# Transformer trunk with latent, sliding-window and stick-breaking attention and pooling

A Trainium2 kernel in Tile, and a series of changes to it. Each change is traced through the code, then its result is given.

The kernel runs two layers of latent and sliding-window attention, then a block of stick-breaking attention with meta tokens and windowed pooling, and normalises the result. Each projection is a matrix product on TensorE, mostly through `gemm`, whose F32 operands are split into `hi` and `lo` F32R parts, three matmuls per product, accumulating in "mm" PSUM tiles; `plan()` queues the weight tiles in `wq`, and `next_w` loads them ahead through the `wp` pool. Attention heads are Python generators in `side`; `step_side` advances the first two between weight units, and they use "at" PSUM tiles. Nearly all SBUF data lives in one tag "s" of NSLOT slots, while VectorE, ScalarE and GpSimd do the norms, gates and softmax work. The waits for a tile's data are derived from the accesses to it in code order, and a tile takes its slot at its first write.

## The inputs

The reference program's inputs, by name, type and shape:

~~~text
x: float32 [1, 512, 2048]
attn_norm_g: float32 [2, 2048]
w_in: float32 [2, 2048, 4032]
swa_sinks: float32 [2, 16]
q_a_norm_g: float32 [2, 384]
kv_a_norm_g: float32 [2, 256]
w_q_b: float32 [2, 384, 1536]
w_kv_b: float32 [2, 256, 2048]
w_out: float32 [2, 2048, 2048]
final_norm_g: float32 [2048]
meta_tokens_2: float32 [16, 2048]
norm_gain_2: float32 [1, 2048]
w_in_2: float32 [1, 2048, 10240]
pool_w_2: float32 [1, 4, 256, 256]
pool_scale_2: float32 [1, 1024]
w_attn_up_2: float32 [1, 1024, 2048]
w_pool_up_2: float32 [1, 1024, 2048]
w_out_2: float32 [1, 2048, 2048]
final_gain_2: float32 [2048]
~~~

## The kernel

This version passes the check below.

~~~python
import math
from collections import deque
from contextlib import ExitStack
import numpy as np
import concourse.bass as bass
import concourse.tile as tile
from concourse import mybir
from concourse.masks import make_identity
from concourse._compat import with_exitstack
F32 = mybir.dt.float32
F32R = mybir.dt.float32r
AF = mybir.ActivationFunctionType
ALU = mybir.AluOpType
AX = mybir.AxisListType
P = 128
S = 512
NB = S // P
DM = 2048
NC = DM // P
DEPTH = 2
EPS = 1e-6
NEG = -1e30
NM = 16
W = S + NM
HW_ = W // 2
NPAIR = 8
NHEAD = 8
SB = 8
MLA_SCALE = 192.0 ** -0.5
SB_SCALE = 128.0 ** -0.5
SLOPES = [2.0 ** (-8.0 * (h + 1) / 16.0) for h in range(16)]
POOL_W = (2, 4, 8, 16)
NSLOT = 77
WCOLS = 1024
V_ATTN_G = 0
V_QA_G = V_ATTN_G + DEPTH * NC
V_KV_G = V_QA_G + DEPTH * 3
V_FIN1 = V_KV_G + DEPTH * 2
V_NORM2 = V_FIN1 + NC
V_PSC = V_NORM2 + NC
V_FIN2 = V_PSC + 8
V_SINK = V_FIN2 + NC
V_N = V_SINK + DEPTH * 16
C_COS = 0
C_SIN = C_COS + S
C_DELTA = C_SIN + S
C_DIAG = C_DELTA + 256
C_MASKB = C_DIAG + P
C_NTRI = C_MASKB + S
C_NTRIM = C_NTRI + P
C_NONE = C_NTRIM + P
C_WIN = C_NONE + P
C_ROWM = C_WIN + 240
C_N = C_ROWM + 8
@with_exitstack
def trunk_kernel(ctx, tc, xT, w_in, w_qkv, w_out, w_in2, w_pool, w_aup, w_pup, w_out2, metaT, vec, cst, outT):
    nc = tc.nc
    const = ctx.enter_context(tc.tile_pool(name="const", bufs=1))
    slots = ctx.enter_context(tc.tile_pool(name="slots", bufs=NSLOT))
    wp = ctx.enter_context(tc.tile_pool(name="wp", bufs=2))
    small = ctx.enter_context(tc.tile_pool(name="small", bufs=4))
    psum = ctx.enter_context(tc.tile_pool(name="psum", bufs=1, space=bass.MemoryType.PSUM))
    nc.scalar.preload_act_table_set("natural_log_exp_and_others")
    def slot(name, dt=F32, cols=S):
        t = slots.tile([P, W], dt, tag="s", name=name)
        return t[:, :cols]
    def ps_mm(name, cols=S):
        return psum.tile([P, S], F32, tag="mm", name=name, bufs=3)[:, :cols]
    def ps_at(name, cols=S):
        return psum.tile([P, S], F32, tag="at", name=name, bufs=5)[:, :cols]
    def f32(t):
        return t.bitcast(F32)
    def tt(out, a, b, op):
        nc.vector.tensor_tensor(out, a, b, op)
    def stt(out, a, s, b, op0, op1):
        nc.vector.scalar_tensor_tensor(out, a, s, b, op0, op1)
    def act(out, x, func, bias=0.0, scale=1.0, accum_out=None):
        if accum_out is None:
            nc.scalar.activation(out, x, func, bias=bias, scale=scale)
        else:
            nc.scalar.activation(out, x, func, bias=bias, scale=scale, accum_out=accum_out)
    def split(src, name, cols=S, hi=None, lo=None):
        if hi is None:
            hi = slot(name + "h", F32R, cols)
            lo = slot(name + "l", F32R, cols)
        nc.scalar.copy(hi, src)
        tt(lo, src, f32(hi), ALU.subtract)
        return hi, lo
    def mm3(out, ah, al, bh, bl, start, stop):
        nc.tensor.matmul(out, ah, bh, start=start, stop=False)
        nc.tensor.matmul(out, ah, bl, start=False, stop=False)
        nc.tensor.matmul(out, al, bh, start=False, stop=stop)
    vecs = const.tile([P, V_N], F32, name="vecs")
    nc.sync.dma_start(vecs, vec)
    ident = const.tile([P, P], F32, name="ident")
    make_identity(nc, ident)
    ones = const.tile([P, P], F32, name="ones")
    nc.vector.memset(ones, 1.0)
    def vcol(i):
        return vecs[:, i:i + 1]
    wq = deque()
    wready = deque()
    def load_w():
        src, n = wq.popleft()
        raw = wp.tile([P, WCOLS], F32, tag="wr", name="wr", bufs=3)[:, :n]
        hi = wp.tile([P, WCOLS], F32R, tag="wh", name="wh")[:, :n]
        lo = wp.tile([P, WCOLS], F32R, tag="wl", name="wl")[:, :n]
        nc.sync.dma_start(raw, src)
        nc.scalar.copy(hi, raw)
        tt(lo, raw, f32(hi), ALU.subtract)
        wready.append((hi, lo))
    def next_w():
        while len(wready) < 2 and wq:
            load_w()
        return wready.popleft()
    def gemm(nu, nk, rhs, wide=False):
        if wide:
            ps = [ps_mm("mmA", HW_), ps_mm("mmB", HW_)]
            cuts = [slice(0, HW_), slice(HW_, W)]
        else:
            ps = [ps_mm("mm")]
            cuts = None
        n = nu * nk
        for u in range(nu):
            wh, wl = next_w()
            for h in range(len(ps)):
                for k in range(nk):
                    c = u * nk + k
                    bh, bl = rhs(c)
                    if wide:
                        bh, bl = bh[:, cuts[h]], bl[:, cuts[h]]
                    elif bh.shape[1] == W:
                        bh, bl = bh[:, NM:W], bl[:, NM:W]
                    sl = slice(k * P, (k + 1) * P)
                    mm3(ps[h], wh[:, sl], wl[:, sl], bh, bl, c == 0, c == n - 1)
            yield None
        yield ps if wide else ps[0]
    side = deque()
    def step_side(n=1):
        for _ in range(n):
            for g in list(side)[:2]:
                try:
                    next(g)
                except StopIteration:
                    side.remove(g)
    def flush_side():
        while side:
            step_side()
    def run_gemm(nu, nk, rhs, wide=False, steps=1):
        res = None
        for r in gemm(nu, nk, rhs, wide):
            if r is None:
                step_side(steps)
            else:
                res = r
        return res
    def rsqrt_of(out, msum, inv_d, n):
        m = slot("rs_m", F32, n)
        t = slot("rs_t", F32, n)
        nc.vector.tensor_scalar(m, msum, inv_d, EPS, op0=ALU.mult, op1=ALU.add)
        act(t, m, AF.Ln)
        act(out, t, AF.Exp, scale=-0.5)
        stt(t, out, -0.5, out, ALU.mult, ALU.mult)
        tt(t, t, m, ALU.mult)
        stt(out, t, 1.5, out, ALU.add, ALU.mult)
    def colsum(acc, n=S):
        ps = ps_at("csum", n)
        nc.tensor.matmul(ps, ones, acc, start=True, stop=True)
        return ps
    class SumSq:
        def __init__(self, name, cols=S):
            self.acc = None
            self.name = name
            self.cols = cols
        def add(self, x, n=None):
            q = slot(self.name + "q", F32, self.cols)
            act(q, x, AF.Square)
            if self.acc is None:
                self.acc = q
            else:
                nc.gpsimd.tensor_tensor(self.acc, self.acc, q, ALU.add)
    def gate_sigmoid(g, name):
        a = slot(name + "a")
        act(a, g, AF.Abs)
        act(a, a, AF.Exp, scale=-1.0)
        act(a, a, AF.Ln, bias=1.0)
        stt(a, g, 0.0, a, ALU.min, ALU.subtract)
        act(a, a, AF.Exp)
        return a
    def gate_silu(ps, r, name):
        g = slot(name + "g")
        tt(g, ps, r, ALU.mult)
        a = gate_sigmoid(g, name)
        tt(g, g, a, ALU.mult)
        return g
    cos_t = slot("cos_t")
    sin_t = slot("sin_t")
    delta_t = slot("delta_t", F32, 256)
    diag_raw = slot("diag_raw", F32, P)
    diag_r = slot("diag_r", F32R, P)
    ident_r = const.tile([P, P], F32R, name="ident_r")
    nc.vector.tensor_copy(ident_r, ident)
    def load_consts1():
        nc.sync.dma_start(cos_t, cst[:, C_COS:C_COS + S])
        nc.sync.dma_start(sin_t, cst[:, C_SIN:C_SIN + S])
        nc.sync.dma_start(delta_t, cst[:, C_DELTA:C_DELTA + 256])
        nc.sync.dma_start(diag_raw, cst[:, C_DIAG:C_DIAG + P])
        nc.vector.tensor_copy(diag_r, diag_raw)
    xd = [tc.dram_tile([P, NC, S], F32, name=f"xd{i}") for i in range(2)]
    def split_g(x, g, name):
        hi = slot(name + "h", F32R)
        lo = slot(name + "l", F32R)
        nc.scalar.mul(hi, x, g)
        stt(lo, x, g, f32(hi), ALU.mult, ALU.subtract)
        return hi, lo
    def swa_prep(kf, vf):
        kz = []
        for kv in range(2):
            h = slot(f"kz{kv}h", F32R)
            l = slot(f"kz{kv}l", F32R)
            on = slice(kv * 64, kv * 64 + 64)
            off = slice(64 - kv * 64, 128 - kv * 64)
            nc.gpsimd.memset(f32(h[off]), 0.0)
            nc.gpsimd.memset(f32(l[off]), 0.0)
            split(kf[on], "", hi=h[on], lo=l[on])
            kz.append((h, l))
        tp = ps_at("vtp")
        for b in range(NB):
            nc.tensor.transpose(tp[:, b * P:(b + 1) * P], vf[:, b * P:(b + 1) * P], ident)
        tv = tp.rearrange("p (b c) -> p b c", c=P)
        vz = []
        for kv in range(2):
            h = slot(f"vz{kv}h", F32R)
            l = slot(f"vz{kv}l", F32R)
            hv = h.rearrange("p (b c) -> p b c", c=P)
            lv = l.rearrange("p (b c) -> p b c", c=P)
            on = slice(kv * 64, kv * 64 + 64)
            off = slice(64 - kv * 64, 128 - kv * 64)
            nc.gpsimd.memset(f32(hv[:, :, off]), 0.0)
            nc.gpsimd.memset(f32(lv[:, :, off]), 0.0)
            split(tv[:, :, on], "", hi=hv[:, :, on], lo=lv[:, :, on])
            vz.append((h, l))
        return kz, vz
    def swa_pair(i, qps, r, kz, vz, nsink, gate, ydst):
        qf = slot("qf")
        stt(qf, qps, 0.125, r, ALU.mult, ALU.mult)
        qh, ql = split(qf, "q")
        yield
        nm = small.tile([P, 8], F32, tag="nm", name="nm")
        rs = small.tile([P, 8], F32, tag="rs", name="rs")
        es = small.tile([P, 8], F32, tag="es", name="es")
        pts = []
        for b in range(NB):
            sc = ps_at("sc")
            for kv in range(2):
                kh, kl = kz[kv]
                lo_k = max(b - 1, 0) * P
                dst = sc[:, kv * 256 + (P if b == 0 else 0):kv * 256 + 256]
                qs = slice(b * P, (b + 1) * P)
                ks = slice(lo_k, (b + 1) * P)
                mm3(dst, qh[:, qs], ql[:, qs], kh[:, ks], kl[:, ks], True, True)
            pt = slot("p")
            c0 = P if b == 0 else 0
            for kv in range(2):
                stt(pt[:, kv * 256 + c0:kv * 256 + 256], delta_t[:, c0:256], -SLOPES[kv * 8 + i],
                    sc[:, kv * 256 + c0:kv * 256 + 256], ALU.mult, ALU.add)
            pv = pt.rearrange("p (h k) -> p h k", k=256)[:, :, c0:256]
            nb = nm[:, 2 * b:2 * b + 2]
            nc.vector.tensor_reduce(nb, pv, AX.X, ALU.max, negate=True)
            tt(nb, nb, nsink[:, 2 * i:2 * i + 2], ALU.min)
            for kv in range(2):
                j = 2 * b + kv
                act(pv[:, kv, :], pv[:, kv, :], AF.Exp, bias=nm[:, j:j + 1], accum_out=rs[:, j:j + 1])
            pts.append(pt)
            yield
        for b in range(NB):
            tt(es[:, 2 * b:2 * b + 2], nm[:, 2 * b:2 * b + 2], nsink[:, 2 * i:2 * i + 2], ALU.subtract)
        act(es, es, AF.Exp)
        tt(rs, rs, es, ALU.add)
        nc.vector.reciprocal(rs, rs)
        for b in range(NB):
            c0 = P if b == 0 else 0
            for kv in range(2):
                j = 2 * b + kv
                v = pts[b][:, kv * 256 + c0:kv * 256 + 256]
                nc.vector.tensor_scalar(v, v, rs[:, j:j + 1], None, op0=ALU.mult)
        yield
        o = ps_at("o")
        first = True
        for j in (0, 2, 1, 3):
            nq = 2 if j < 3 else 1
            tp = ps_at("tp")
            th = slot("pTh", F32R)
            tl = slot("pTl", F32R)
            for kv in range(2):
                for a in range(nq):
                    src = pts[j + a][:, kv * 256 + (1 - a) * P:kv * 256 + (2 - a) * P]
                    nc.tensor.transpose(tp[:, (kv * nq + a) * P:(kv * nq + a + 1) * P], src, ident)
            n = 2 * nq * P
            split(tp[:, :n], "", hi=th[:, :n], lo=tl[:, :n])
            dst = o[:, j * P:(j + nq) * P]
            js = slice(j * P, (j + 1) * P)
            for kv in range(2):
                vh, vl = vz[kv]
                cs = slice(kv * nq * P, (kv + 1) * nq * P)
                mm3(dst, vh[:, js], vl[:, js], th[:, cs], tl[:, cs], first, j == 3 and kv == 1)
                first = False
            yield
        while ("a", i) not in gate:
            yield
        y = slot("ya")
        tt(y, o, gate.pop(("a", i)), ALU.mult)
        ydst[8 + i] = y
    def lora_norm(pss, gcol, name):
        sq = SumSq(name + "s")
        for t in pss:
            sq.add(t)
        cs = colsum(sq.acc)
        rc = slot(name + "r")
        rsqrt_of(rc, cs, 1.0 / (len(pss) * P), S)
        out = []
        for k, t in enumerate(pss):
            tt(t, t, rc, ALU.mult)
            out.append(split_g(t, vcol(gcol + k), f"{name}{k}"))
        return out
    def rope_of(ps, name):
        a = slot(name + "a")
        b = slot(name + "b")
        tt(a, ps, cos_t, ALU.mult)
        for q in range(4):
            src = slice(32 * q, 32 * q + 32)
            d = 32 * (q ^ 1)
            tt(b[d:d + 32], ps[src], sin_t[src], ALU.mult)
        tt(a, a, b, ALU.add)
        return a
    def mla_proj(cqn, ckvn):
        res = {}
        wh, wl = next_w()
        for hh in range(2):
            ps = ps_mm("qn")
            for k in range(3):
                sl = slice(hh * 384 + k * P, hh * 384 + (k + 1) * P)
                mm3(ps, wh[:, sl], wl[:, sl], *cqn[k], k == 0, k == 2)
            res["qn", hh] = split(ps, f"qn{hh}")
        kn_w = [(wh[:, 768:1024], wl[:, 768:1024])]
        ps = ps_mm("kn")
        for k in range(2):
            sl = slice(k * P, (k + 1) * P)
            mm3(ps, kn_w[0][0][:, sl], kn_w[0][1][:, sl], *ckvn[k], k == 0, k == 1)
        res["kn", 0] = split(ps, "kn0")
        step_side()
        wh, wl = next_w()
        ps = ps_mm("qr")
        for k in range(3):
            sl = slice(k * P, (k + 1) * P)
            mm3(ps, wh[:, sl], wl[:, sl], *cqn[k], k == 0, k == 2)
        qr = rope_of(ps, "qr")
        for hh in range(2):
            t = slot(f"qrs{hh}", F32R)
            on = slice(64 * hh, 64 * hh + 64)
            off = slice(64 - 64 * hh, 128 - 64 * hh)
            split(qr[on], "", hi=t[on], lo=t[off])
            res["qr", hh] = t
        ps = ps_mm("kn")
        for k in range(2):
            sl = slice(384 + k * P, 384 + (k + 1) * P)
            mm3(ps, wh[:, sl], wl[:, sl], *ckvn[k], k == 0, k == 1)
        res["kn", 1] = split(ps, "kn1")
        wh, wl = next_w()
        for bb in range(2):
            ps = ps_mm("v")
            for b2 in range(2):
                b = bb * 2 + b2
                ts = slice(b * P, (b + 1) * P)
                for k in range(2):
                    ch, cl = ckvn[k]
                    sl = slice(k * 256, (k + 1) * 256)
                    dst = ps[:, b2 * 256:(b2 + 1) * 256]
                    mm3(dst, ch[:, ts], cl[:, ts], wh[:, sl], wl[:, sl], k == 0, k == 1)
            res["v", bb] = split(ps, f"v{bb}")
        step_side()
        return res
    def mla_head(h, pr, kr, gate, ydst):
        hh = h % 2
        qh, ql = pr["qn", hh]
        kh, kl = pr["kn", hh]
        qr = pr["qr", hh]
        krh, krl = kr
        yield
        nm = small.tile([P, 4], F32, tag="nm4", name="nm4")
        rs = small.tile([P, 4], F32, tag="rs4", name="rs4")
        pts = []
        for i in range(NB):
            n = (i + 1) * P
            sc = ps_at("msc")
            qs = slice(i * P, n)
            nc.tensor.matmul(sc[:, :n], qh[:, qs], kh[:, :n], start=True, stop=False)
            nc.tensor.matmul(sc[:, :n], qh[:, qs], kl[:, :n], start=False, stop=False)
            nc.tensor.matmul(sc[:, :n], ql[:, qs], kh[:, :n], start=False, stop=False)
            nc.tensor.matmul(sc[:, :n], qr[:, qs], krh[:, :n], start=False, stop=False)
            nc.tensor.matmul(sc[:, i * P:n], ident_r, diag_r, start=False, stop=False)
            nc.tensor.matmul(sc[:, :n], qr[:, qs], krl[:, :n], start=False, stop=True)
            p = slot("mp")
            nc.vector.tensor_reduce(nm[:, i:i + 1], sc[:, :n], AX.X, ALU.max, negate=True)
            nc.vector.tensor_scalar(nm[:, i:i + 1], nm[:, i:i + 1], MLA_SCALE, None, op0=ALU.mult)
            act(p[:, :n], sc[:, :n], AF.Exp, bias=nm[:, i:i + 1], scale=MLA_SCALE, accum_out=rs[:, i:i + 1])
            nc.vector.reciprocal(rs[:, i:i + 1], rs[:, i:i + 1])
            nc.vector.tensor_scalar(p[:, :n], p[:, :n], rs[:, i:i + 1], None, op0=ALU.mult)
            pts.append(p)
            yield
        o = ps_at("mo")
        for js in ((0,), (1, 3), (2,)):
            tp = ps_at("mtp")
            off = 0
            offs = {}
            for j in js:
                offs[j] = off
                for i in range(j, NB):
                    nc.tensor.transpose(tp[:, off:off + P], pts[i][:, j * P:(j + 1) * P], ident)
                    off += P
            th = slot("mTh", F32R)
            tl = slot("mTl", F32R)
            split(tp[:, :off], "", hi=th[:, :off], lo=tl[:, :off])
            for j in js:
                vh, vl = pr["v", j // 2]
                vs = slice((j % 2) * 256 + hh * P, (j % 2) * 256 + hh * P + P)
                cs = slice(offs[j], offs[j] + (NB - j) * P)
                mm3(o[:, j * P:], vh[:, vs], vl[:, vs], th[:, cs], tl[:, cs], j == 0, j == 2)
            yield
        y = slot("yb")
        tt(y, o, gate, ALU.mult)
        ydst[h] = y
    seq1 = [("cq", 0), ("cq", 1), ("cq", 2), ("ckv", 0), ("ckv", 1), ("kr", 0)]
    for p in range(4):
        seq1 += [("gb", 2 * p), ("gb", 2 * p + 1), ("p", p)]
    seq1 += [("ka", 0), ("va", 0), ("qa", 0)]
    for i in range(1, NPAIR):
        seq1 += [("qa", i), ("ga", i - 1)]
    seq1 += [("ga", NPAIR - 1)]
    seq2 = []
    for hd in range(SB):
        seq2 += [("k", hd), ("q", hd), ("v", hd), ("ga", hd)]
    for g in range(4):
        seq2 += [("u", 2 * g), ("u", 2 * g + 1), ("gp", 2 * g), ("gp", 2 * g + 1), ("pw", g)]
    for j in range(NC):
        seq2 += [("ma", j), ("mp", j), ("au", j), ("pu", j)]
    def plan():
        for lay in range(DEPTH):
            t = 0
            for kind, i in seq1:
                if kind == "p":
                    wq.append((w_qkv[lay, i, :, 0:1024], 1024))
                    wq.append((w_qkv[lay, i, :, 1024:1664], 640))
                    wq.append((w_qkv[lay, i, :, 1664:2176], 512))
                else:
                    for u in range(2):
                        wq.append((w_in[lay, t, u], WCOLS))
                    t += 1
            for j in range(NC):
                for u in range(2):
                    wq.append((w_out[lay, j, u], WCOLS))
        t = 0
        for kind, i in seq2:
            if kind == "pw":
                wq.append((w_pool[i], 512))
            elif kind == "au":
                wq.append((w_aup[i], WCOLS))
            elif kind == "pu":
                wq.append((w_pup[i], WCOLS))
            else:
                for u in range(2):
                    wq.append((w_in2[t, u], WCOLS))
                t += 1
        for j in range(NC):
            for u in range(2):
                wq.append((w_out2[j, u], WCOLS))
    plan()
    def layer(lay, h, r, x_src, x_dst):
        nsink = small.tile([P, 16], F32, tag="nsink", name="nsink", bufs=2)
        nc.vector.tensor_scalar(nsink, vecs[:, V_SINK + 16 * lay:V_SINK + 16 * lay + 16], -1.0, None, op0=ALU.mult)
        def scaled(name):
            ps = run_gemm(2, 8, hget)
            t = slot(name)
            tt(t, ps, r, ALU.mult)
            return t
        hget = lambda c: h[c]
        y = [None] * NC
        gate = {}
        cq, ckv = [], []
        cqn = ckvn = kr = kz = vz = ka = None
        for kind, i in seq1:
            if kind == "cq":
                cq.append(scaled("cq"))
                if i == 2:
                    cqn = lora_norm(cq, V_QA_G + 3 * lay, "cqn")
            elif kind == "ckv":
                ckv.append(scaled("ckv"))
                if i == 1:
                    ckvn = lora_norm(ckv, V_KV_G + 2 * lay, "ckvn")
            elif kind == "kr":
                krf = scaled("krf")
                kr = split(rope_of(krf, "kr"), "krs")
            elif kind == "gb":
                gate["b", i] = gate_silu(run_gemm(2, 8, hget, steps=2), r, "gb")
            elif kind == "p":
                pr = mla_proj(cqn, ckvn)
                for hh in range(2):
                    side.append(mla_head(2 * i + hh, pr, kr, gate["b", 2 * i + hh], y))
            elif kind == "ka":
                ka = scaled("kaf")
            elif kind == "va":
                kz, vz = swa_prep(ka, scaled("vaf"))
            elif kind == "qa":
                ps = run_gemm(2, 8, hget, steps=2)
                side.append(swa_pair(i, ps, r, kz, vz, nsink, gate, y))
                step_side()
            elif kind == "ga":
                gate["a", i] = gate_silu(run_gemm(2, 8, hget, steps=2), r, "ga")
        ys = [None] * NC
        def yget(c):
            if ys[c] is None:
                ys[c] = split(y[c], f"y{c}")
                y[c] = None
            return ys[c]
        sq = SumSq("x")
        if lay == 0:
            outs = []
        else:
            sq2 = SumSq("xg")
        res = []
        for j in range(NC):
            xo = slot("xo")
            nc.sync.dma_start(xo, x_src[:, j, :])
            ps = None
            for g in gemm(2, 8, yget):
                if g is None:
                    flush_side()
                else:
                    ps = g
            xn = slot("xn")
            tt(xn, ps, xo, ALU.add)
            nc.sync.dma_start(x_dst[:, j, :], xn)
            sq.add(xn)
            if lay == 0:
                res.append(split_g(xn, vcol(V_ATTN_G + NC * (lay + 1) + j), "h"))
            else:
                xg = slot("xg")
                nc.vector.tensor_scalar(xg, xn, vcol(V_FIN1 + j), None, op0=ALU.mult)
                sq2.add(xg)
                g2 = vcol(V_NORM2 + j)
                hi = slot("Xh", F32R, W)
                lo = slot("Xl", F32R, W)
                nc.scalar.mul(hi[:, NM:], xg, g2)
                stt(lo[:, NM:], xg, g2, f32(hi)[:, NM:], ALU.mult, ALU.subtract)
                mt = metas[:, j * NM:(j + 1) * NM]
                nc.scalar.mul(hi[:, :NM], mt, g2)
                stt(lo[:, :NM], mt, g2, f32(hi)[:, :NM], ALU.mult, ALU.subtract)
                res.append((hi, lo))
        r1 = slot("r", F32, S)
        rsqrt_of(r1, colsum(sq.acc), 1.0 / DM, S)
        if lay == 0:
            return res, r1
        cs2 = colsum(sq2.acc)
        s = slot("sc2", F32, W)
        m = slot("m2")
        tt(m, cs2, r1, ALU.mult)
        tt(m, m, r1, ALU.mult)
        rsqrt_of(s[:, NM:], m, 1.0 / DM, S)
        tt(s[:, NM:], s[:, NM:], r1, ALU.mult)
        rsqrt_of(s[:, :NM], colsum(metasq, NM), 1.0 / DM, NM)
        return res, r1, s
    sq0 = SumSq("x0")
    h = []
    for c in range(NC):
        xs = slot("xs")
        nc.sync.dma_start(xs, xT[:, c, :])
        h.append(split_g(xs, vcol(V_ATTN_G + c), "h"))
        sq0.add(xs)
        if c == 1:
            load_w()
            load_w()
    load_consts1()
    r0 = slot("r")
    rsqrt_of(r0, colsum(sq0.acc), 1.0 / DM, S)
    h, r = layer(0, h, r0, xT, xd[0])
    metas = slot("metas", F32, NM * NC)
    nc.sync.dma_start(metas, metaT)
    mq = slot("mq", F32, NM * NC)
    act(mq, metas, AF.Square)
    metasq = slot("metasq", F32, NM)
    nc.vector.tensor_reduce(metasq, mq.rearrange("p (c t) -> p t c", t=NM), AX.X, ALU.add)
    X2, r1, sc2 = layer(1, h, r, xd[0], xd[1])
    h = r = r0 = None
    maskB = slot("maskB", F32R)
    tri = slot("tri", F32R, 2 * P)
    none = slot("none", F32R, P)
    nwin = slot("nwin", F32R, 240)
    zwh = slot("zwh", F32R, 480)
    zwl = slot("zwl", F32R, 480)
    VM = slot("VM", F32, P)
    rowm = small.tile([P, 8], F32, tag="rowm", name="rowm", bufs=1)
    for dst, src, n in ((maskB, C_MASKB, S), (tri, C_NTRI, 2 * P), (none, C_NONE, P), (nwin, C_WIN, 240)):
        raw = slot("craw", F32, n)
        nc.sync.dma_start(raw, cst[:, src:src + n])
        nc.vector.tensor_copy(dst, raw)
    nc.sync.dma_start(rowm, cst[:, C_ROWM:C_ROWM + 8])
    for z in (zwh, zwl):
        nc.gpsimd.memset(f32(z), 0.0)
    zM = slot("zM")
    RM = slot("RM")
    def mms(out, ah, al, bh, bl, start, stop):
        nc.tensor.matmul(out, ah, bh, start=start, stop=False, skip_group_check=True)
        nc.tensor.matmul(out, ah, bl, start=False, stop=False, skip_group_check=True)
        nc.tensor.matmul(out, al, bh, start=False, stop=stop, skip_group_check=True)
    def mm2(out, a, bh, bl, start, stop):
        nc.tensor.matmul(out, a, bh, start=start, stop=False, skip_group_check=True)
        nc.tensor.matmul(out, a, bl, start=False, stop=stop, skip_group_check=True)
    def softplus(z, name):
        t = slot(name, F32, z.shape[1])
        act(t, z, AF.Abs)
        act(t, t, AF.Exp, scale=-1.0)
        act(t, t, AF.Ln, bias=1.0)
        stt(t, z, 0.0, t, ALU.max, ALU.add)
        return t
    WHERE = {0: (0, 0), 1: (1, 0), 3: (1, 384), 2: (2, 0)}
    def sb_head(hd, q, k, v, o_raw):
        qh, ql = q
        kh, kl = k
        vh, vl = v
        zb = [ps_at("zA"), ps_at("zB"), ps_at("zC", 256)]
        def region(j, frm=None):
            frm = j if frm is None else frm
            bk, c0 = WHERE[j]
            return bk, slice(c0 + (frm - j) * P, c0 + (NB - j) * P)
        def ks(j):
            return slice(NM + j * P, NM + (j + 1) * P)
        mms(zb[0], kh[:, ks(0)], kl[:, ks(0)], qh, ql, True, False)
        nc.tensor.matmul(zb[0][:, :P], ident_r, maskB[:, :P], start=False, stop=True, skip_group_check=True)
        mms(zb[2], kh[:, ks(2)], kl[:, ks(2)], qh[:, 256:], ql[:, 256:], True, False)
        nc.tensor.matmul(zb[2][:, :P], ident_r, maskB[:, :P], start=False, stop=True, skip_group_check=True)
        nc.tensor.matmul(zb[1], ident_r, maskB, start=True, stop=False, skip_group_check=True)
        mms(zb[1][:, :384], kh[:, ks(1)], kl[:, ks(1)], qh[:, 128:], ql[:, 128:], False, False)
        mms(zb[1][:, 384:], kh[:, ks(3)], kl[:, ks(3)], qh[:, 384:], ql[:, 384:], False, True)
        yield
        spt = [split(softplus(z, "sp"), "sp", z.shape[1]) for z in zb]
        yield
        def sp(j, frm=None):
            bk, sl = region(j, frm)
            return spt[bk][0][:, sl], spt[bk][1][:, sl]
        for j in range(NB):
            bk, sl = region(j)
            mm2(zb[bk][:, sl], tri[:, :P], *sp(j), False, j == 3)
            for j2 in range(j + 1, NB):
                bk, sl = region(j, j2)
                mm2(zb[bk][:, sl], none, *sp(j2), False, True)
        zo = (hd % 2) * 240 + 112
        nc.vector.tensor_copy(zwh[:, zo:zo + NM], f32(kh)[:, :NM])
        nc.vector.tensor_copy(zwl[:, zo:zo + NM], f32(kl)[:, :NM])
        win = slice(zo - NM * hd, zo - NM * hd + P)
        pm = ps_at("zm")
        mm3(pm, zwh[:, win], zwl[:, win], qh, ql, True, True)
        if hd == 0:
            nc.scalar.copy(zM, pm)
        else:
            tt(zM, pm, zM, ALU.add)
        yield
        pm = ps_at("rm")
        wn = nwin[:, 112 - NM * hd:240 - NM * hd]
        for j in range(NB):
            mm2(pm[:, j * P:], wn, *sp(j), j == 0, j == NB - 1)
        if hd == 0:
            nc.scalar.copy(RM, pm)
        else:
            tt(RM, pm, RM, ALU.add)
        At = []
        for z in zb:
            a = slot("A", F32, z.shape[1])
            act(a, z, AF.Exp)
            At.append(split(a, "A", z.shape[1]))
        yield
        o = ps_at("so")
        for j in (0, 1, 2, 3):
            bk, sl = region(j)
            vs = slice(j * P, (j + 1) * P)
            mm3(o[:, j * P:], vh[:, vs], vl[:, vs], At[bk][0][:, sl], At[bk][1][:, sl], j == 0, j == 3)
        orw = slot("oraw")
        nc.scalar.copy(orw, o)
        o_raw[hd] = orw
    def wide(ps, name):
        t = slot(name, F32, W)
        tt(t[:, :HW_], ps[0], sc2[:, :HW_], ALU.mult)
        tt(t[:, HW_:], ps[1], sc2[:, HW_:], ALU.mult)
        return t
    sr = sc2[:, NM:]
    def v_prep(hd, vf):
        nc.gpsimd.tensor_copy(VM[:, hd * NM:(hd + 1) * NM], vf[:, :NM])
        tp = ps_at("vt")
        for j in range(NB):
            nc.tensor.transpose(tp[:, j * P:(j + 1) * P], vf[:, NM + j * P:NM + (j + 1) * P], ident)
        return split(tp, "v")
    o_raw = {}
    gates = {}
    oa = [None] * SB
    op = [None] * 8
    def meta_final():
        while len(o_raw) < SB:
            yield
        sp = split(softplus(zM, "spm"), "spm")
        pm = ps_at("lm")
        mm2(pm, tri[:, P:], *sp, True, True)
        L = slot("Lm")
        nc.gpsimd.tensor_tensor(L, zM, RM, ALU.add)
        tt(L, pm, L, ALU.add)
        act(L, L, AF.Exp)
        Ah, Al = split(L, "Am")
        pv = ps_at("vmt", P)
        nc.tensor.transpose(pv, VM, ident)
        vm = slot("vm", F32, P)
        nc.scalar.copy(vm, pv)
        vmh, vml = split(vm, "vm", P)
        yield
        for hd in range(SB):
            mh = slot("mh", F32R, 2 * P)
            nc.vector.tensor_scalar(mh[:, :P], f32(vmh), rowm[:, hd:hd + 1], None, op0=ALU.mult)
            nc.vector.tensor_scalar(mh[:, P:], f32(vml), rowm[:, hd:hd + 1], None, op0=ALU.mult)
            ps = ps_at("om")
            mm3(ps, mh[:, :P], mh[:, P:], Ah, Al, True, True)
            t = o_raw.pop(hd)
            tt(t, ps, t, ALU.add)
            tt(t, t, gates.pop(("a", hd)), ALU.mult)
            oa[hd] = split(t, f"oa{hd}")
            yield
    def pool_sums(uf, w):
        cur = uf
        n = 1
        lo_c = 0
        while n < w:
            lo_c += n
            t = slot("pl", F32, W)
            nc.gpsimd.tensor_tensor(t[:, lo_c:], cur[:, lo_c:], cur[:, lo_c - n:W - n], ALU.add)
            cur = t
            n *= 2
        d = slot("pd")
        stt(d, cur[:, NM:], 1.0 / w, uf[:, NM:], ALU.mult, ALU.subtract)
        return split(d, "pd")
    x2 = lambda c: X2[c]
    merged = tc.dram_tile([P, NC, S], F32, name="merged")
    qkv = {}
    pooled = {}
    sa = sp_ = ya = None
    for kind, i in seq2:
        if kind == "k":
            qkv["k"] = split(wide(run_gemm(2, 8, x2, True), "kf"), "k", W)
        elif kind == "q":
            t = slot("qf")
            stt(t, run_gemm(2, 8, x2), SB_SCALE, sr, ALU.mult, ALU.mult)
            qkv["q"] = split(t, "q")
        elif kind == "v":
            qkv["v"] = v_prep(i, wide(run_gemm(2, 8, x2, True), "vf"))
            side.append(sb_head(i, qkv["q"], qkv["k"], qkv["v"], o_raw))
            if i == SB - 1:
                side.append(meta_final())
        elif kind == "ga":
            gates["a", i] = gate_silu(run_gemm(2, 8, x2), sr, "ga")
        elif kind == "u":
            pooled[i] = pool_sums(wide(run_gemm(2, 8, x2, True), "uf"), POOL_W[i // 2])
        elif kind == "gp":
            gates["p", i] = gate_silu(run_gemm(2, 8, x2), sr, "gp")
        elif kind == "pw":
            wh, wl = next_w()
            rhs = [pooled.pop(2 * i), pooled.pop(2 * i + 1)]
            for d in range(2):
                ps = ps_mm("pw")
                for k in range(2):
                    sl = slice(d * 256 + k * P, d * 256 + (k + 1) * P)
                    mm3(ps, wh[:, sl], wl[:, sl], *rhs[k], k == 0, k == 1)
                t = slot("mix")
                stt(t, ps, vcol(V_PSC + 2 * i + d), gates.pop(("p", 2 * i + d)), ALU.mult, ALU.mult)
                op[2 * i + d] = split(t, "op")
            if i == 3:
                flush_side()
        elif kind in ("ma", "mp"):
            ps = run_gemm(2, 8, x2)
            t = slot("sg")
            tt(t, ps, sr, ALU.mult)
            t = gate_sigmoid(t, "sg")
            if kind == "ma":
                sa = t
            else:
                sp_ = t
        elif kind == "au":
            ya = slot("ym")
            tt(ya, run_gemm(1, 8, lambda c: oa[c]), sa, ALU.mult)
        elif kind == "pu":
            yp = slot("yp")
            tt(yp, run_gemm(1, 8, lambda c: op[c]), sp_, ALU.mult)
            nc.gpsimd.tensor_tensor(ya, ya, yp, ALU.add)
            nc.sync.dma_start(merged[:, i, :], ya)
    X2 = oa = op = None
    mg = []
    for c in range(NC):
        t = slot("mgr")
        nc.sync.dma_start(t, merged[:, c, :])
        mg.append(split(t, f"mg{c}"))
    sq3 = SumSq("o")
    outs = []
    for j in range(NC):
        hs = slot("hs")
        nc.sync.dma_start(hs, xd[1][:, j, :])
        stt(hs, hs, vcol(V_FIN1 + j), r1, ALU.mult, ALU.mult)
        ps = run_gemm(2, 8, lambda c: mg[c])
        tt(hs, ps, hs, ALU.add)
        sq3.add(hs)
        outs.append(hs)
    r3 = slot("r3")
    rsqrt_of(r3, colsum(sq3.acc), 1.0 / DM, S)
    for j in range(NC):
        stt(outs[j], outs[j], vcol(V_FIN2 + j), r3, ALU.mult, ALU.mult)
        nc.sync.dma_start(outT[:, j, :], outs[j])
def _consts():
    c = np.zeros((P, C_N), np.float32)
    pos = np.arange(S, dtype=np.float32)
    inv = (np.float32(10000.0) ** (-np.arange(0, 64, 2, dtype=np.float32) / np.float32(64))).astype(np.float32)
    ang = (inv[:, None] * pos[None, :]).astype(np.float32)
    cos, sin = np.cos(ang), np.sin(ang)
    c[:, C_COS:C_COS + S] = np.tile(cos, (4, 1))
    c[:, C_SIN:C_SIN + S] = np.concatenate([sin, -sin, sin, -sin], 0)
    q = np.arange(P)[:, None]
    k = np.arange(256)[None, :]
    d = P + q - k
    c[:, C_DELTA:C_DELTA + 256] = np.where((d >= 0) & (d < P), d, 1e30)
    k = np.arange(P)[None, :]
    c[:, C_DIAG:C_DIAG + P] = np.where(k > q, NEG, 0.0)
    strict = np.where(q >= k, NEG, 0.0)
    c[:, C_MASKB:C_MASKB + P] = strict
    c[:, C_MASKB + 384:C_MASKB + 512] = strict
    c[:, C_NTRI:C_NTRI + P] = np.where(q >= k, -1.0, 0.0)
    c[:, C_NTRIM:C_NTRIM + P] = np.where((q >= k) & (q // NM == k // NM), -1.0, 0.0)
    c[:, C_NONE:C_NONE + P] = -1.0
    c[:, C_WIN + 112:C_WIN + 128] = -1.0
    c[:, C_ROWM:C_ROWM + 8] = q // NM == np.arange(8)[None, :]
    return c
def _tiles(w, rows=None):
    K, M = w.shape
    nk = min(K // P, 8)
    a = w.reshape(K // (nk * P), nk, P, M // P, P).transpose(3, 0, 2, 1, 4)
    return a.reshape(M // P, K // (nk * P), P, nk * P)
def _cols(v):
    return np.asarray(v).reshape(-1, P).T
_PAIR = np.concatenate([np.r_[i * 64:(i + 1) * 64, (i + 8) * 64:(i + 9) * 64] for i in range(NPAIR)])
def _in_cols():
    qa, ka, va, ga, cq, ckv, kr, gb = np.cumsum([0, 1024, 128, 128, 1024, 384, 256, 64])
    r = np.arange
    cols = [cq + r(384), ckv + r(256), kr + r(64), kr + r(64), gb + r(1024), ka + r(128), va + r(128)]
    cols.append(qa + _PAIR[:P])
    for i in range(1, NPAIR):
        cols += [qa + _PAIR[i * P:(i + 1) * P], ga + _PAIR[(i - 1) * P:i * P]]
    cols.append(ga + _PAIR[7 * P:])
    return np.concatenate(cols)
def _in2_cols():
    q, k, v, ga, u, gp, ma, mp = np.cumsum([0, 1024, 1024, 1024, 1024, 1024, 1024, 2048])
    cols = []
    for h in range(SB):
        cols += [k + h * P, q + h * P, v + h * P, ga + h * P]
    for g in range(4):
        cols += [u + 2 * g * P, u + (2 * g + 1) * P, gp + 2 * g * P, gp + (2 * g + 1) * P]
    for j in range(NC):
        cols += [ma + j * P, mp + j * P]
    return np.concatenate([c + np.arange(P) for c in cols])
def _qkv_pack(wq, wkv):
    def kc(w):
        return w.reshape(-1, P, w.shape[1]).transpose(1, 0, 2).reshape(P, -1)
    out = []
    for p in range(4):
        h0, h1 = 2 * p, 2 * p + 1
        qn = [kc(wq[:, h * 192:h * 192 + 128]) for h in (h0, h1)]
        kn = [kc(wkv[:, h * 256:h * 256 + 128]) for h in (h0, h1)]
        qr = kc(np.concatenate([wq[:, h * 192 + 128:(h + 1) * 192] for h in (h0, h1)], 1))
        v = kc(np.concatenate([wkv[:, h * 256 + 128:(h + 1) * 256] for h in (h0, h1)], 1))
        out.append(np.concatenate([qn[0], qn[1], kn[0], qr, kn[1], v], 1))
    return np.stack(out)
def kernel(**inputs):
    import concourse.bacc as bacc
    from concourse.bass_utils import run_bass_kernel_spmd
    a = {k: np.asarray(v) for k, v in inputs.items()}
    in_cols = _in_cols()
    out_rows = np.concatenate([1024 + np.arange(1024), _PAIR])
    sinks = a["swa_sinks"].reshape(DEPTH, 2, NPAIR).transpose(0, 2, 1).reshape(-1)
    host = {
        "xT": a["x"][0].T.reshape(NC, P, S).transpose(1, 0, 2),
        "w_in": np.stack([_tiles(a["w_in"][l][:, in_cols]) for l in range(DEPTH)]),
        "w_qkv": np.stack([_qkv_pack(a["w_q_b"][l], a["w_kv_b"][l]) for l in range(DEPTH)]),
        "w_out": np.stack([_tiles(a["w_out"][l][out_rows]) for l in range(DEPTH)]),
        "w_in2": _tiles(a["w_in_2"][0][:, _in2_cols()]),
        "w_pool": np.stack([_tiles(a["pool_w_2"][0, g])[:, 0].transpose(1, 0, 2).reshape(P, 512) for g in range(4)]),
        "w_aup": _tiles(a["w_attn_up_2"][0])[:, 0],
        "w_pup": _tiles(a["w_pool_up_2"][0])[:, 0],
        "w_out2": _tiles(a["w_out_2"][0]),
        "metaT": a["meta_tokens_2"].T.reshape(NC, P, NM).transpose(1, 0, 2).reshape(P, NC * NM),
        "vec": np.concatenate([_cols(a["attn_norm_g"]), _cols(a["q_a_norm_g"]), _cols(a["kv_a_norm_g"]),
                               _cols(a["final_norm_g"]), _cols(a["norm_gain_2"]), _cols(a["pool_scale_2"]),
                               _cols(a["final_gain_2"]), np.broadcast_to(sinks, (P, sinks.size))], 1),
        "cst": _consts(),
    }
    nc = bacc.Bacc("TRN2", target_bir_lowering=False, num_devices=1)
    arrays, args = {}, []
    for name, v in host.items():
        v = np.ascontiguousarray(v)
        arrays[f"in_{name}"] = v
        args.append(nc.dram_tensor(f"in_{name}", v.shape, F32, kind="ExternalInput").ap())
    out = nc.dram_tensor("out_0", (P, NC, S), F32, kind="ExternalOutput").ap()
    with tile.TileContext(nc) as tc:
        trunk_kernel(tc, *args, out)
    r = run_bass_kernel_spmd(nc, [arrays], core_ids=[0])
    got = np.asarray(r.results[0]["out_0"])
    return np.ascontiguousarray(got.transpose(1, 0, 2).reshape(DM, S).T)[None]
~~~

## The check

Each version is built for the chip and then run in the instruction-level simulator with its race detector on. The run must end, and the outputs must be finite and agree with the reference within bounds. A version can fail by a data race (a PSUM bank conflict among them), a semaphore race, a deadlock, NaN or inf, wrong values, a read of memory that it has not written, or a refusal by the build. The simulator fills memory that was never written with NaN and refuses most reads of bytes that still belong to an earlier tile. Tile gives a tile its slot at its first write; tiles of one tag take their slots in the order in which the code first writes them, while other ready work may be reordered; a deadlock over slots is found when the kernel is built.

## Change 1, to the kernel above

~~~diff
--- before.py
+++ after.py
@@ -30,7 +30,27 @@
 SB_SCALE = 128.0 ** -0.5
 SLOPES = [2.0 ** (-8.0 * (h + 1) / 16.0) for h in range(16)]
 POOL_W = (2, 4, 8, 16)
+GRP = 3
 NSLOT = 77
+def _order1():
+    seq = [("cq", 0), ("cq", 1), ("cq", 2), ("ckv", 0), ("ckv", 1), ("kr", 0)]
+    for p in range(4):
+        seq += [("pa", p), ("gb", 2 * p), ("pb", p), ("pc", p), ("gb", 2 * p + 1)]
+    seq += [("ka", 0), ("va", 0), ("qa", 0)]
+    for i in range(1, NPAIR):
+        seq += [("qa", i), ("ga", i - 1)]
+    return seq + [("ga", NPAIR - 1)]
+def _order2():
+    seq = []
+    for hd in range(SB):
+        seq += [("k", hd), ("q", hd), ("v", hd), ("ga", hd)]
+    for g in range(4):
+        seq += [("u", 2 * g), ("u", 2 * g + 1), ("gp", 2 * g), ("gp", 2 * g + 1), ("pw", g)]
+    for j in range(NC):
+        seq += [("ma", j), ("mp", j), ("au", j), ("pu", j)]
+    return seq
+SEQ1 = _order1()
+SEQ2 = _order2()
 WCOLS = 1024
 V_ATTN_G = 0
 V_QA_G = V_ATTN_G + DEPTH * NC
@@ -65,9 +85,9 @@
         t = slots.tile([P, W], dt, tag="s", name=name)
         return t[:, :cols]
     def ps_mm(name, cols=S):
-        return psum.tile([P, S], F32, tag="mm", name=name, bufs=3)[:, :cols]
+        return psum.tile([P, S], F32, tag="mm", name=name, bufs=4)[:, :cols]
     def ps_at(name, cols=S):
-        return psum.tile([P, S], F32, tag="at", name=name, bufs=5)[:, :cols]
+        return psum.tile([P, S], F32, tag="at", name=name, bufs=4)[:, :cols]
     def f32(t):
         return t.bitcast(F32)
     def tt(out, a, b, op):
~~~

The change adds a module-level GRP and the lists SEQ1 and SEQ2, and resizes the PSUM tags, "mm" from three buffers to four and "at" from five to four. Two things are to be checked: whether the "at" tiles that the interleaved `side` generators and `colsum` keep live fit in four buffers, and whether the kernel's loops and `plan()` still walk the same `seq1` and `seq2`.

A PSUM tile is `[P, S]` in F32, 2 KiB per partition, which is one of eight banks according to the Trainium skill (PSUM — Partial Sum Buffer); 4 + 4 fills them. `step_side` advances only `list(side)[:2]`. A `mla_head` or `swa_pair` carries one "at" tile over a yield, its `o`; each `sc` or `tp` is read in the stretch that writes it, so two generators need three tiles. `sb_head` carries the three of `zb` plus one `pm` at a time: four. It takes five `next` calls, and eight `step_side` calls lie between two appends, so two never overlap. `meta_final` idles until the last `oraw` is written, and every `colsum` runs with `side` empty. First writes of a tag follow code order, so only earlier tiles hold slots, and four suffice.

`plan()` and both loops read `seq1` and `seq2`, which `trunk_kernel` still builds itself. Nothing reads `SEQ1`, `SEQ2` or `GRP`, and the module-level calls find `NPAIR`, `SB` and `NC` already bound. The weights and their consumers keep one order.

Verdict: it passes the check.

Result: the version passed the check.

## Change 2, on top of change 1

~~~diff
--- before.py
+++ after.py
@@ -111,7 +111,7 @@
         nc.tensor.matmul(out, ah, bl, start=False, stop=False)
         nc.tensor.matmul(out, al, bh, start=False, stop=stop)
     vecs = const.tile([P, V_N], F32, name="vecs")
-    nc.sync.dma_start(vecs, vec)
+    nc.scalar.dma_start(vecs, vec)
     ident = const.tile([P, P], F32, name="ident")
     make_identity(nc, ident)
     ones = const.tile([P, P], F32, name="ones")
@@ -155,6 +155,21 @@
                     mm3(ps[h], wh[:, sl], wl[:, sl], bh, bl, c == 0, c == n - 1)
             yield None
         yield ps if wide else ps[0]
+    def gemm_group(nt, nu, nk, rhs):
+        ps = [ps_mm("mm") for _ in range(nt)]
+        n = nu * nk
+        for u in range(nu):
+            for t in range(nt):
+                wh, wl = next_w()
+                for k in range(nk):
+                    c = u * nk + k
+                    bh, bl = rhs(c)
+                    if bh.shape[1] == W:
+                        bh, bl = bh[:, NM:W], bl[:, NM:W]
+                    sl = slice(k * P, (k + 1) * P)
+                    mm3(ps[t], wh[:, sl], wl[:, sl], bh, bl, c == 0, c == n - 1)
+                yield None
+        yield ps
     side = deque()
     def step_side(n=1):
         for _ in range(n):
@@ -166,9 +181,9 @@
     def flush_side():
         while side:
             step_side()
-    def run_gemm(nu, nk, rhs, wide=False, steps=1):
+    def run_gemm(nu, nk, rhs, wide=False, steps=1, group=0):
         res = None
-        for r in gemm(nu, nk, rhs, wide):
+        for r in gemm_group(group, nu, nk, rhs) if group else gemm(nu, nk, rhs, wide):
             if r is None:
                 step_side(steps)
             else:
@@ -464,6 +479,10 @@
         seq2 += [("u", 2 * g), ("u", 2 * g + 1), ("gp", 2 * g), ("gp", 2 * g + 1), ("pw", g)]
     for j in range(NC):
         seq2 += [("ma", j), ("mp", j), ("au", j), ("pu", j)]
+    def grouped(w, t0, n):
+        for u in range(2):
+            for t in range(t0, t0 + n):
+                wq.append((w[t, u], WCOLS))
     def plan():
         for lay in range(DEPTH):
             t = 0
@@ -472,11 +491,16 @@
                     wq.append((w_qkv[lay, i, :, 0:1024], 1024))
                     wq.append((w_qkv[lay, i, :, 1024:1664], 640))
                     wq.append((w_qkv[lay, i, :, 1664:2176], 512))
+                elif kind == "cq":
+                    if i == 0:
+                        grouped(w_in[lay], 0, GRP)
+                    t += 1
                 else:
                     for u in range(2):
                         wq.append((w_in[lay, t, u], WCOLS))
                     t += 1
-            for j in range(NC):
+            grouped(w_out[lay], 0, GRP)
+            for j in range(GRP, NC):
                 for u in range(2):
                     wq.append((w_out[lay, j, u], WCOLS))
         t = 0
@@ -491,7 +515,8 @@
                 for u in range(2):
                     wq.append((w_in2[t, u], WCOLS))
                 t += 1
-        for j in range(NC):
+        grouped(w_out2, 0, GRP)
+        for j in range(GRP, NC):
             for u in range(2):
                 wq.append((w_out2[j, u], WCOLS))
     plan()
@@ -510,8 +535,11 @@
         cqn = ckvn = kr = kz = vz = ka = None
         for kind, i in seq1:
             if kind == "cq":
-                cq.append(scaled("cq"))
-                if i == 2:
+                if i == 0:
+                    for ps in run_gemm(2, 8, hget, group=GRP):
+                        t = slot("cq")
+                        tt(t, ps, r, ALU.mult)
+                        cq.append(t)
                     cqn = lora_norm(cq, V_QA_G + 3 * lay, "cqn")
             elif kind == "ckv":
                 ckv.append(scaled("ckv"))
@@ -548,18 +576,27 @@
         else:
             sq2 = SumSq("xg")
         res = []
+        def tiles_of(rhs):
+            n = 0
+            for g in gemm_group(GRP, 2, 8, rhs):
+                if g is None:
+                    n += 1
+                    if n == GRP:
+                        flush_side()
+                    elif n < GRP:
+                        step_side(2)
+                else:
+                    yield from g
+            for j in range(GRP, NC):
+                yield run_gemm(2, 8, rhs)
+        pst = tiles_of(yget)
         for j in range(NC):
             xo = slot("xo")
-            nc.sync.dma_start(xo, x_src[:, j, :])
-            ps = None
-            for g in gemm(2, 8, yget):
-                if g is None:
-                    flush_side()
-                else:
-                    ps = g
+            nc.gpsimd.dma_start(xo, x_src[:, j, :])
+            ps = next(pst)
             xn = slot("xn")
             tt(xn, ps, xo, ALU.add)
-            nc.sync.dma_start(x_dst[:, j, :], xn)
+            nc.gpsimd.dma_start(x_dst[:, j, :], xn)
             sq.add(xn)
             if lay == 0:
                 res.append(split_g(xn, vcol(V_ATTN_G + NC * (lay + 1) + j), "h"))
@@ -591,14 +628,16 @@
         return res, r1, s
     sq0 = SumSq("x0")
     h = []
+    xs = []
     for c in range(NC):
-        xs = slot("xs")
-        nc.sync.dma_start(xs, xT[:, c, :])
-        h.append(split_g(xs, vcol(V_ATTN_G + c), "h"))
-        sq0.add(xs)
-        if c == 1:
+        if c in (0, 2, 6):
             load_w()
-            load_w()
+        xs.append(slot("xs"))
+        nc.sync.dma_start(xs[c], xT[:, c, :])
+    for c in range(NC):
+        h.append(split_g(xs[c], vcol(V_ATTN_G + c), "h"))
+        sq0.add(xs[c])
+    xs = None
     load_consts1()
     r0 = slot("r")
     rsqrt_of(r0, colsum(sq0.acc), 1.0 / DM, S)
@@ -815,20 +854,22 @@
             yp = slot("yp")
             tt(yp, run_gemm(1, 8, lambda c: op[c]), sp_, ALU.mult)
             nc.gpsimd.tensor_tensor(ya, ya, yp, ALU.add)
-            nc.sync.dma_start(merged[:, i, :], ya)
+            nc.gpsimd.dma_start(merged[:, i, :], ya)
     X2 = oa = op = None
     mg = []
     for c in range(NC):
         t = slot("mgr")
-        nc.sync.dma_start(t, merged[:, c, :])
+        nc.gpsimd.dma_start(t, merged[:, c, :])
         mg.append(split(t, f"mg{c}"))
     sq3 = SumSq("o")
     outs = []
+    mget = lambda c: mg[c]
+    first3 = run_gemm(2, 8, mget, group=GRP)
     for j in range(NC):
         hs = slot("hs")
-        nc.sync.dma_start(hs, xd[1][:, j, :])
+        nc.gpsimd.dma_start(hs, xd[1][:, j, :])
         stt(hs, hs, vcol(V_FIN1 + j), r1, ALU.mult, ALU.mult)
-        ps = run_gemm(2, 8, lambda c: mg[c])
+        ps = first3[j] if j < GRP else run_gemm(2, 8, mget)
         tt(hs, ps, hs, ALU.add)
         sq3.add(hs)
         outs.append(hs)
@@ -836,7 +877,7 @@
     rsqrt_of(r3, colsum(sq3.acc), 1.0 / DM, S)
     for j in range(NC):
         stt(outs[j], outs[j], vcol(V_FIN2 + j), r3, ALU.mult, ALU.mult)
-        nc.sync.dma_start(outT[:, j, :], outs[j])
+        nc.gpsimd.dma_start(outT[:, j, :], outs[j])
 def _consts():
     c = np.zeros((P, C_N), np.float32)
     pos = np.arange(S, dtype=np.float32)
~~~

The change computes the first GRP tiles of three projections through `gemm_group`, loads all `xs` tiles before splitting them, and moves several DMAs to other queues. Two things are to be checked: whether the order in which `plan()` fills `wq` matches the order of the `next_w` calls, and whether the third early `load_w` can obtain its `wh` and `wl` slots with `bufs=2`.

`grouped` appends `w[t, u]` with `u` outside and three `t` inside; `gemm_group` calls `next_w` in that same nest, six entries for six calls. `t += 1` still runs for each `cq`, so `ckv` starts at 3. For `w_out` and `w_out2` the six come first, then two per j from GRP, as `tiles_of` and the last loop consume them. Three open accumulations use three of four "mm" banks, and `n == GRP` flushes `side` before u = 1 reads `y[8]` to `y[15]`.

Three early `load_w` calls meet three `wr` slots but two of `wh` and `wl`. The third `nc.scalar.copy(hi, raw)` waits for the first pair, which is free after its subtract and the 24 matmuls of the first unit. Those need `h[0]` to `h[7]` and one "mm" slot, and nothing of the third pair. A slot is taken only at first write and other ready work may pass, so the wait ends. The first two `next_w` calls then load nothing.

The moved DMAs that store data and load it back go through the tracked tiles `xd` and `merged`, and the others touch tracked SBUF tiles; completion waits order them, whatever the queue.

Verdict: it passes the check.

Result: the version passed the check.

## Change 3, on top of change 2

~~~diff
--- before.py
+++ after.py
@@ -31,26 +31,7 @@
 SLOPES = [2.0 ** (-8.0 * (h + 1) / 16.0) for h in range(16)]
 POOL_W = (2, 4, 8, 16)
 GRP = 3
-NSLOT = 77
-def _order1():
-    seq = [("cq", 0), ("cq", 1), ("cq", 2), ("ckv", 0), ("ckv", 1), ("kr", 0)]
-    for p in range(4):
-        seq += [("pa", p), ("gb", 2 * p), ("pb", p), ("pc", p), ("gb", 2 * p + 1)]
-    seq += [("ka", 0), ("va", 0), ("qa", 0)]
-    for i in range(1, NPAIR):
-        seq += [("qa", i), ("ga", i - 1)]
-    return seq + [("ga", NPAIR - 1)]
-def _order2():
-    seq = []
-    for hd in range(SB):
-        seq += [("k", hd), ("q", hd), ("v", hd), ("ga", hd)]
-    for g in range(4):
-        seq += [("u", 2 * g), ("u", 2 * g + 1), ("gp", 2 * g), ("gp", 2 * g + 1), ("pw", g)]
-    for j in range(NC):
-        seq += [("ma", j), ("mp", j), ("au", j), ("pu", j)]
-    return seq
-SEQ1 = _order1()
-SEQ2 = _order2()
+NSLOT = 73
 WCOLS = 1024
 V_ATTN_G = 0
 V_QA_G = V_ATTN_G + DEPTH * NC
@@ -77,7 +58,7 @@
     nc = tc.nc
     const = ctx.enter_context(tc.tile_pool(name="const", bufs=1))
     slots = ctx.enter_context(tc.tile_pool(name="slots", bufs=NSLOT))
-    wp = ctx.enter_context(tc.tile_pool(name="wp", bufs=2))
+    wp = ctx.enter_context(tc.tile_pool(name="wp", bufs=3))
     small = ctx.enter_context(tc.tile_pool(name="small", bufs=4))
     psum = ctx.enter_context(tc.tile_pool(name="psum", bufs=1, space=bass.MemoryType.PSUM))
     nc.scalar.preload_act_table_set("natural_log_exp_and_others")
@@ -130,7 +111,7 @@
         tt(lo, raw, f32(hi), ALU.subtract)
         wready.append((hi, lo))
     def next_w():
-        while len(wready) < 2 and wq:
+        while len(wready) < 3 and wq:
             load_w()
         return wready.popleft()
     def gemm(nu, nk, rhs, wide=False):
~~~

The change removes the unused order lists, lowers NSLOT from 77 to 73, raises the `wp` pool to three buffers, and lets `next_w` keep three weight tiles ready. Two things are to be checked: whether the "s" tiles live together in the output loop of `layer` fit in 73 slots, and whether `load_w` running three ahead always finds `wr`, `wh` and `wl` slots that get released.

In the output loop `ys` holds 32 tiles, `res` at most 30 while `ys` is still read, and six others make 68, under 73. `next_w` tops `wready` up to three and pops one; the pair popped before has only earlier readers, so three `wh` and `wl` slots suffice, and `wr` is free after its split.

What decides is `mla_head` in layer 1, with heads 4 and 5 in `side`. When head 4 reaches i = 1, live are 32 of `h`, `r`, four constants, `metas` and `metasq`, ten of `cqn` and `ckvn`, two of `kr`, fourteen of `pr`, two gates, four `yb` and two `mp`: 73. The `act` into `mp` needs a 74th.

Scores of i = 1 and 2 for both heads fill the four "at" slots, each waiting for its `mp`. The i = 3 scores, last readers of `qn`, `kn` and `qr`, need a fifth. Two gate products and two new `qn` products hold all four "mm" slots, waiting for "s" slots behind `mp`; so `kn` gets none, and `cqn` and `ckvn` stay held. Every other holder has readers behind these. Nothing is released, and the weight loads stall too.

Verdict: it deadlocks.

Result: the version deadlocked.

~~~text
DeadlockException: Deadlock detected!
Tile mp_7833 (needed by I-7836, InstActivation from kernel.py::82) is waiting for a slot of tag 's' of pool 'slots' (bufs=73); all of that tag's slots are held by ckvn0h_6477, ckvn0l_6478, ckvn1h_6482, ckvn1l_6483, cos_t_80, cqn0h_6320, cqn0l_6321, cqn1h_6325, cqn1l_6326, cqn2h_6330, cqn2l_6331, delta_t_82, diag_r_84, gbg_7424, gbg_7596, hh_5115, hh_5127, hh_5139, hh_5212, hh_5285, hh_5358, hh_5431, hh_5504, hh_5577, hh_5650, hh_5723, hh_5796, hh_5869, hh_5942, hh_6015, hh_6088, hl_5116, hl_5128, hl_5140, hl_5213, hl_5286, hl_5359, hl_5432, hl_5505, hl_5578, hl_5651, hl_5724, hl_5797, hl_5870, [cut]
Tile msc_7918 (needed by I-7919, InstMatmult from kernel.py::413) is waiting for a slot of tag 'at' of pool 'psum' (bufs=4); all of that tag's slots are held by msc_7826, msc_7839, msc_7852, msc_7865.
[cut]
~~~

## Change 4, to the kernel above

~~~diff
--- before.py
+++ after.py
@@ -703,8 +703,6 @@
     oa = [None] * SB
     op = [None] * 8
     def meta_final():
-        while len(o_raw) < SB:
-            yield
         sp = split(softplus(zM, "spm"), "spm")
         pm = ps_at("lm")
         mm2(pm, tri[:, P:], *sp, True, True)
~~~

The change deletes the loop at the head of `meta_final` that yields until `o_raw` holds SB entries, so its body starts at its first step. Two things are to be checked: whether every `o_raw.pop(hd)` and `gates.pop(("a", hd))` finds its entry, and whether `zM` and `RM` hold the contributions of all eight `sb_head` calls when `meta_final` reads them.

`meta_final` is appended right after `sb_head` 7, and `step_side` advances both, `sb_head` first. It handles head `hd` in its call hd + 2, so `o_raw.pop(7)` and `gates.pop(("a", 7))` come in call 9. `sb_head` 7 stores `o_raw[7]` in its fifth call, and the gate is stored after the two steps of its own `run_gemm`. Heads 0 to 6 ended earlier: five calls each, with eight steps between appends. Every pop finds its entry.

`sb_head` adds to `zM` in its third call and to `RM` in its fourth. `meta_final` now reads both in its first call, through `softplus(zM, "spm")` and the add into `L`, when `sb_head` 7 has had one call. Both hold seven contributions. The later adds only wait for these reads, so there is no race.

Heads 0 to 6 add zeros to rows 112 to 127, the block of head 7. Its `L` there is only minus a sum of `softplus(0)`, so its sixteen meta weights are finite but wrong. `rowm` column 7 selects these rows for `oa[7]`, which every `au` product reads, so the error reaches the output.

Verdict: it gives wrong values.

Result: the version gave wrong values.

~~~text
output 0 (1, 512, 2048): relative error 1.649e-01 (under 2e-2 is asked for); farthest at (0, 272, 1551): -0.0855373963713646 for 2.887545585632324
~~~
